# A change to a kernel

A Trainium2 kernel in raw Bass. Each change is traced through the code before it is run; then its result is given, and at the end why.

## The inputs

From the reference program:

~~~python
D_MODEL = 1024
BATCH = 1
SEQ = 512
DEPTH = 2
GRID_W = 64
CTX_LEN = 256
N_MIXERS = 2
N_MLA_LAYERS = (DEPTH + 1) // 2
N_CONV_LAYERS = DEPTH // 2
MLA_HEADS = 8
QK_NOPE = 128
QK_ROPE = 64
QK_DIM = QK_NOPE + QK_ROPE
V_DIM = 128
Q_LORA = 384
KV_LORA = 256
ROPE_FREQS = QK_ROPE // 4
ROPE_THETA = 10000.0
ATTN_SCALE = QK_DIM ** -0.5
Q_BLOCK = 128
CONV_WIDTH = 3
N_EXPERTS = 16
EC_CAPACITY = 2
D_EXPERT = 1024
EPS = 1e-6
ADA_INIT = 0.5
kernel_name = "hybrid_mla_shortconv_ecmoe_dit"
_drawn_inputs = setup_inputs
def setup_inputs(seed: int = 0) -> dict:
    key = jax.random.key(seed)
    ks = jax.random.split(key, 24)
    def nrm(k, shape, scale):
        return jax.random.normal(k, shape, jnp.float32) * scale
    return {
        "x": nrm(ks[0], (BATCH, SEQ, D_MODEL), 1.0),
        "c": nrm(ks[1], (BATCH, D_MODEL), 1.0),
        "ctx": nrm(ks[2], (BATCH, CTX_LEN, D_MODEL), 1.0),
        "c_ctx": nrm(ks[3], (D_MODEL,), 1.0),
        "norm_mix": 1.0 + nrm(ks[4], (DEPTH, D_MODEL), 0.1),
        "norm_ffn": 1.0 + nrm(ks[5], (DEPTH, D_MODEL), 0.1),
        "ada_w": nrm(ks[6], (DEPTH, D_MODEL, 6 * D_MODEL), ADA_INIT * D_MODEL ** -0.5),
        "ada_b": nrm(ks[7], (DEPTH, 6 * D_MODEL), 0.01),
        "mla_w_in": nrm(ks[8], (N_MLA_LAYERS, D_MODEL, Q_LORA + KV_LORA + QK_ROPE), D_MODEL ** -0.5),
        "mla_q_norm": 1.0 + nrm(ks[9], (N_MLA_LAYERS, Q_LORA), 0.1),
        "mla_w_qb": nrm(ks[10], (N_MLA_LAYERS, Q_LORA, MLA_HEADS * QK_DIM), Q_LORA ** -0.5),
        "mla_kv_norm": 1.0 + nrm(ks[11], (N_MLA_LAYERS, KV_LORA), 0.1),
        "mla_w_kvb": nrm(ks[12], (N_MLA_LAYERS, KV_LORA, MLA_HEADS * (QK_NOPE + V_DIM)), KV_LORA ** -0.5),
        "mla_q_gain": 1.0 + nrm(ks[13], (N_MLA_LAYERS, QK_DIM), 0.1),
        "mla_k_gain": 1.0 + nrm(ks[14], (N_MLA_LAYERS, QK_DIM), 0.1),
        "mla_w_out": nrm(ks[15], (N_MLA_LAYERS, MLA_HEADS * V_DIM, D_MODEL), (MLA_HEADS * V_DIM) ** -0.5),
        "conv_w_in": nrm(ks[16], (N_CONV_LAYERS, D_MODEL, 3 * D_MODEL), D_MODEL ** -0.5),
        "conv_w": nrm(ks[17], (N_CONV_LAYERS, CONV_WIDTH, D_MODEL), CONV_WIDTH ** -0.5),
        "conv_w_out": nrm(ks[18], (N_CONV_LAYERS, D_MODEL, D_MODEL), D_MODEL ** -0.5),
        "router_w": nrm(ks[19], (DEPTH, D_MODEL, N_EXPERTS), D_MODEL ** -0.5),
        "exp_w_gate": nrm(ks[20], (DEPTH, N_EXPERTS, D_MODEL, D_EXPERT), D_MODEL ** -0.5),
        "exp_w_up": nrm(ks[21], (DEPTH, N_EXPERTS, D_MODEL, D_EXPERT), D_MODEL ** -0.5),
        "exp_w_down": nrm(ks[22], (DEPTH, N_EXPERTS, D_EXPERT, D_MODEL), D_EXPERT ** -0.5),
    }
def setup_inputs(seed=0):
    import zlib
    import numpy as np
    out = dict(_drawn_inputs(seed))
    spreads = {}
    factors = {'ctx': 4.267,
     'ada_b': 3.113,
     'mla_q_norm': 8.0,
     'mla_kv_norm': 5.673,
     'mla_q_gain': 8.0,
     'mla_k_gain': 8.0,
     'norm_ffn': 4.217}
    for name, (base, spread) in spreads.items():
        noise = np.random.default_rng([zlib.crc32(name.encode()), seed]).standard_normal(out[name].shape)
        drawn = base * np.exp(spread * noise) if base else spread * noise
        out[name] = __import__('jax').numpy.asarray(drawn.astype(out[name].dtype))
    for name, factor in factors.items():
        out[name] = (out[name] * factor).astype(out[name].dtype)
    return out
~~~

## The kernel

This version passes the check below. Parts that the changes do not touch are left out, as marked.

~~~python
from contextlib import ExitStack
import numpy as np
import concourse.bass as bass
from concourse import mybir
F32 = mybir.dt.float32
U32 = mybir.dt.uint32
ALU = mybir.AluOpType
ACT = mybir.ActivationFunctionType
AX = mybir.AxisListType
P = 128
BANK = 512
GRID_W = 64
# ... lines 13 to 15 left out
class Chain:
    def __init__(self, eng, sem):
        self.eng, self.sem, self.n = eng, sem, 0
    def link(self, ins):
        self.n = self.n + 1
        ins.then_inc(self.sem, 1)
        self.eng.wait_ge(self.sem, self.n)
def wait(eng, sem, n):
    if not (isinstance(n, int) and n <= 0):
        eng.wait_ge(sem, n)
def build(nc, x, c, ctx, c_ctx, norm_mix, norm_ffn, ada_w, ada_b, mla_w_in, mla_q_norm, mla_w_qb,
          mla_kv_norm, mla_w_kvb, mla_q_gain, mla_k_gain, mla_w_out, conv_w_in, conv_w, conv_w_out,
          router_w, exp_w_gate, exp_w_up, exp_w_down, ident_in, rope_in, tok_in, out):
    _, T, D = x.shape
    CX = ctx.shape[1]
    KEYS = CX + T
    KC = D // P
# ... lines 33 to 37 left out
    NOPE = P
    ROPE = QK - NOPE
    RF = ROPE // 4
    HEADS = mla_w_qb.shape[2] // QK
    PAIRS = HEADS // 2
    LAT = mla_w_in.shape[2]
    VD = mla_w_kvb.shape[2] // HEADS - NOPE
    E, FF = exp_w_gate.shape[1], exp_w_gate.shape[3]
    CAP = EC_CAPACITY * T // E
    SCALE = float(QK) ** -0.5
    HALF = D // 2
    SCR = KEYS // 2
# ... lines 50 to 56 stand in the diff
        def sb(name, cols, dt=F32, rows=P):
            return es.enter_context(nc.sbuf_tensor(name, [rows, cols], dt))[:, :]
        def sem(name):
            return es.enter_context(nc.semaphore(name))
        R = [sb(f"ring{n}", KC * FF) for n in range(3)]
        W = sb("work", 24576)
        PS = es.enter_context(nc.psum_tensor("ps", [P, 8, BANK], F32))
        def view(t, lo, *dims):
            n = int(np.prod(dims))
            v = t[:, lo:lo + n]
            if len(dims) == 2:
                v = v.rearrange("p (a b) -> p a b", b=dims[1])
            if len(dims) == 3:
                v = v.rearrange("p (a b c) -> p a b c", b=dims[1], c=dims[2])
            return v
# ... lines 72 to 77 left out
        cond_T = view(sb("cond_T", KC * 32), 0, KC, 32)
        eps = sb("eps", 1)
        ones = sb("ones", 1)
        ada_part = [sb(f"ada_part{n}", BANK) for n in range(2)]
        junk = W[:, 20480:20480 + D]
# ... lines 83 to 110 left out
        rows_in = view(W, 12288, NT, D)
# ... lines 112 to 114 left out
        kvtoks = [view(t, lo, NT, 2 * (NOPE + VD)) for t, lo in ((R[1], 4096), (W, 12288))]
# ... lines 116 to 121 left out
        first_ada = [view((R[0], W)[u // 2], (u % 2) * 2 * GROUP, 2, GROUP) for u in range(FIRST_LOADS)]
        w_in = view(R[2], 0, KC, LAT)
        hT = view(R[1], 0, KC, KEYS)
        junk_in = view(R[1], 6144, D)
        pT = [view(R[0], j * 3072, NT, T) for j in range(2)]
        pT_both = R[0][:, 0:6144].rearrange("p (j a b) -> p j a b", j=2, b=T)
        sqq = view(R[0], 6144, XT, QK)
        sqk = view(R[0], 6144, NT, NOPE)
        q_rot = view(R[0], 7680, XT, 2 * ROPE)
        rtmp = [R[0][:, 6912 + m * 256:7168 + m * 256] for m in range(3)] + [R[1][:, 7936:8192]]
# ... lines 132 to 140 stand in the diff
        SLOT_AT = [(W, 0), (W, SLOT), (W, 2 * SLOT), (R[1], SLOT), (R[0], 0), (R[0], SLOT), (R[1], 0), (R[2], 0), (R[2], SLOT), (W, 20480)]
        ORDER = [list(range(10)), [7, 8, 0, 1, 2, 4, 3, 6, 5, 9]]
        SLOTS = len(SLOT_AT)
        slot_rows = [view(t, lo, 4, FF) for t, lo in SLOT_AT]
        slot_cols = [view(t, lo, KC, HALF) for t, lo in SLOT_AT]
# ... lines 146 to 151 left out
        def loads_of(L, n):
# ... lines 153 to 156 left out
            return before + sum(slot_of(0, m) == sl for m in range(CHUNKS)) + (sl in CONV_SLOT.values()) + (sl in OUT_SLOT)
        def last_use(sl):
            return max(m for m in range(CHUNKS) if slot_of(0, m) == sl)
        def conv_loads(sl):
            return 1 + sum(slot_of(0, m) == sl for m in range(CHUNKS))
        hT1 = slot_cols[HT1_SLOT]
        xnc = view(W, 16384, XT, D)
# ... lines 164 to 181 left out
        def halves_of(u):
# ... lines 183 to 185 left out
            lo, hi = slice(0, KC // 2), slice(KC // 2, KC)
# ... lines 187 to 199 left out
        acc = view(W, 12288, XT, D)
        mo_tmp = view(W, 18432, HALF)
        xT = [view(t, lo, D) for t, lo in ((W, 16384), SLOT_AT[HT1_SLOT])]
        xnt = [view(t, lo + D, D) for t, lo in ((W, 16384), SLOT_AT[HT1_SLOT])]
# ... lines 204 to 210 left out
        cond_in, vec_in, misc_in = sem("cond_in"), sem("vec_in"), sem("misc_in")
        rows_in_s = [sem("ctx_in"), sem("x_in")]
        win_in, whead_in = [sem("win_in0"), sem("win_in1")], sem("whead_in")
        mixw_in = [sem("mla_out_in")]
        xres_in = sem("xres_in")
        half_in = [sem(f"half_in{n}") for n in range(3)]
        slot_in = [sem(f"slot_in{n}") for n in range(SLOTS)]
        silu_c, consts, setup_T, setup_out = (sem(n) for n in ("silu_c", "consts", "setup_T", "setup_out"))
        std_in, xn_in, inT, inT_a, inT_d = (sem(n) for n in ("std_in", "xn_in", "inT", "inT_a", "inT_d"))
        ada_in = [sem(f"ada_in{u}") for u in range(4)]
# ... lines 221 to 227 stand in the diff
            "lat_done", "lat_a", "lat_d", "lat_std", "lat_n", "latT", "latT_d", "krot_ready"))
        proj, proj_a, proj_d, sq_ready, ss_ready, std_ready, rk_ready, kn_ready, krs_ready = (sem(n) for n in (
            "proj", "proj_a", "proj_d", "sq_ready", "ss_ready", "std_ready", "rk_ready", "kn_ready", "krs_ready"))
        qg_ready, qrot_d, qrot_p, trn, trn_a, trn_d = (sem(n) for n in (
            "qg_ready", "qrot_d", "qrot_p", "trn", "trn_a", "trn_d"))
        s_done, nmax, exp_done, p_norm, pT_done, pT_a, pT_d, pv_done, oT_ready = (sem(n) for n in (
            "s_done", "nmax", "exp_done", "p_norm", "pT_done", "pT_a", "pT_d", "pv_done", "oT_ready"))
        dve_step, act_step, pool_step = sem("dve_step"), sem("act_step"), sem("pool_step")
        conv_mm, p1_copied, joined = (sem(n) for n in ("conv_mm", "p1_copied", "joined"))
        h_summed, w_summed, z_ready, x_final = (sem(n) for n in ("h_summed", "w_summed", "z_ready", "x_final"))
        out_stored, w_scaled = sem("out_stored"), sem("w_scaled")
        def layer_sems(*names):
            return [[sem(f"{n}{L}") for L in range(2)] for n in names]
        mo_done, x_new, xT_a, xT_d, part_ps, affT_sb = layer_sems("mo_done", "x_new", "xT_a", "xT_d", "part_ps", "affT_sb")
        sq, r_ok, xn_ready, xT_ps = (sem(n) for n in ("sq", "r_ok", "xn_ready", "xT_ps"))
        part_ok, lg_done, lg_neg, lg_exp, lg_aff, affT_ps = (sem(n) for n in (
            "part_ok", "lg_done", "lg_neg", "lg_exp", "lg_aff", "affT_ps"))
        xn_st0, xn_st1 = layer_sems("xn_st0_", "xn_st1_")
        cst_ps, cst_ok, slots_f, slots_T, slots_ready = (sem(n) for n in ("cst_ps", "cst_ok", "slots_f", "slots_T", "slots_ready"))
        (used, half_used, tok_ok, xs_in0, xs_in1, xs_T, xs_mod, silu_ok, hid_ok, hid_T, hidT_ok,
         y_ok, pick_ok, spread, added) = layer_sems(
            "used", "half_used", "tok_ok", "xs_in0_", "xs_in1_", "xs_T", "xs_mod",
            "silu_ok", "hid_ok", "hid_T", "hidT_ok", "y_ok", "pick_ok", "spread", "added")
        TILES = [CT + t for t in range(XT)] + list(range(CT))
# ... lines 252 to 267 stand in the diff
            lo = (q // 4) * HALF + q % 4
            return rows[:, lo:lo + HALF - 3:4]
        def nth(t, h):
# ... lines 271 to 278 left out
        def _(sp):
            sp.dma_start(rows_in[:, 0:CT, :], ctx[0].rearrange("(t p) d -> p t d", p=P)).then_inc(rows_in_s[0], 16)
            sp.dma_start(rows_in[:, CT:NT, :], x[0].rearrange("(t p) d -> p t d", p=P)).then_inc(rows_in_s[1], 16)
            for u in range(FIRST_LOADS):
                if u == FIRST_LOADS - 1:
                    sp.wait_ge(vec_in, 16 * 11)
                sp.dma_start(first_ada[u], ada_w[0, 2 * u * P:(2 * u + 2) * P, 0:GROUP].rearrange("(k p) n -> p k n", p=P)
                             ).then_inc(ada_in[u], 16)
# ... lines 287 to 289 left out
            def load_mix_bias(L):
                sp.dma_start(gate_mix, ada_b[L:L + 1, 2 * D:3 * D].to_broadcast([P, D])).then_inc(misc_in, 16)
            def load_ffn_bias(L):
                for h in range(2):
                    sp.dma_start(gate_ffn[64 * h:64 * h + 64, :],
                                  ada_b[L:L + 1, 5 * D + HALF * h:5 * D + HALF * (h + 1)].to_broadcast([64, HALF])
# ... lines 296 to 306 left out
            def load_slice(k):
                sp.dma_start(ada_slice[k % 3], ada_w[0, k * P:(k + 1) * P, 2 * D:4 * D]).then_inc(ada_in[k % 3], 16)
            sp.wait_ge(ada_main, FIRST_LOADS)
# ... lines 310 to 313 left out
            for k in range(3, KC):
                sp.wait_ge(slice_added, k - 2)
                load_slice(k)
            sp.wait_ge(lat_done, NT)
            def load_gate(L, h):
# ... lines 319 to 328 stand in the diff
                                     ada_w[:, m * P:(m + 1) * P, 4 * D:5 * D].rearrange("l p n -> p l n")).then_inc(ada_in[m % 4], 16)
                    sp.wait_ge(slice_added, 2 * KC - 1)
                    load_gate(0, 0)
# ... lines 332 to 350 stand in the diff
                src = w[L, n // 6][half * HALF:(half + 1) * HALF, :].rearrange("(p m) n -> p m n", m=4)
                if n in SPLIT:
                    sp.dma_start(dst[:, 0:2, :], src[:, 0:2, :]).then_inc(half_in[n - SLOTS], 16)
                    sp.wait_ge(used[L], n - SLOTS + 1)
                    sp.dma_start(dst[:, 2:4, :], src[:, 2:4, :]).then_inc(slot_in[slot_of(L, n)], 16)
                else:
                    sp.dma_start(dst, src).then_inc(slot_in[slot_of(L, n)], 16)
            def load_ring(L):
                for n in range(SLOTS, CHUNKS):
                    if n in SPLIT:
                        sp.wait_ge(half_used[L], n - SLOTS + 1)
                    else:
# ... lines 363 to 378 stand in the diff
            sp.wait_ge(mo_done[0], 2 * XT)
            load_chunk(0, 6)
            sp.wait_ge(x_new[0], 2 * XT)
            load_mix_bias(1)
            load_chunk(0, 8)
            load_ring(0)
            def load_conv(m, h):
                sl = CONV_SLOT[m, h]
                sp.dma_start(slot_cols[sl], conv_w_in[0, :, m * D + h * HALF:m * D + (h + 1) * HALF].rearrange("(k p) n -> p k n", p=P)
# ... lines 388 to 402 left out
            load_chunk(1, 0)
            sp.wait_ge(gate_added, 2 * KC)
            load_chunk(1, 1)
# ... lines 406 to 408 left out
            load_chunk(1, 5)
            sp.wait_ge(z_ready, 2 * KC // 2)
            load_ffn_bias(1)
            load_chunk(1, 9)
            sp.wait_ge(mo_done[1], nth(XT - 1, 0))
            load_chunk(1, 7)
            sp.wait_ge(mo_done[1], 2 * XT)
            load_chunk(1, 8)
# ... lines 417 to 419 left out
            load_chunk(1, 6)
# ... lines 421 to 426 left out
        def _(pe):
            mm, tr = nc.tensor.matmul, nc.tensor.transpose
            def ada_slices(bank, src, k0, first, last_k):
                for kk in range(2):
                    for g in range(4):
                        last = mm(PS[32 * g:32 * g + 32, bank, :], cond_T[:, k0 + kk, :], src[:, kk, g * BANK:(g + 1) * BANK],
                                  start=first and kk == 0, stop=last_k and kk == 1)
                return last
# ... lines 435 to 442 stand in the diff
                last.then_inc(ada_main, 1)
            def gate_sum(L, acc_w, bank):
                pe.wait_ge(gate_added, KC * (L + 1))
                for h in range(2):
                    last = mm(PS[64 * h:64 * h + 64, bank, :], ones.to_broadcast([P, 64]), acc_w[:, h * HALF:(h + 1) * HALF],
                              start=True, stop=True)
                last.then_inc(gate_mm, 1)
            def ada_collect(c):
                first = GROUPS[c][0][1]
                sums = ada_part[c % 2]
# ... lines 453 to 489 left out
            pe.wait_ge(ada_rows, 1)
# ... lines 491 to 493 left out
            def low_rank(n):
# ... lines 495 to 504 left out
                for b, lo, hi in cuts:
                    for k in range(KC):
                        if n == 0 and lo == 0:
# ... lines 508 to 510 left out
                        last = mm(PS[:, b, 0:hi - lo], hT[:, k, j * P:(j + 1) * P], w_in[:, k, lo:hi],
# ... lines 512 to 528 left out
                if n >= 1:
                    low_rank_T(n - 1)
            pe.wait_ge(latT_d, XT)
# ... lines 532 to 538 stand in the diff
                    if UNIT_AT[i + 1] <= n < UNIT_AT[i + 2]:
                        pe.wait_ge(proj_d, 5 * (i + 2))
                        pe.wait_ge(unit_added, n)
# ... lines 542 to 548 stand in the diff
                    if n >= 1:
                        pe.wait_ge(oT_ready, 2 * n - 2)
                        wait(pe, pT_a, 8 * (n - 1) + 2 * (min(s, 7) // 2))
                    wait(pe, proj_a, 5 * n + s // 2)
                else:
                    if n >= 1:
                        pe.wait_ge(unit_added, units)
                    if n == 3 and s == 0:
                        pe.wait_ge(ada_rows, 3)
                    wait(pe, proj_d, 5 * n + s // 2)
# ... lines 559 to 567 left out
            def turn(n, groups):
# ... lines 569 to 575 left out
                for g in groups:
                    if g == 0:
                        pe.wait_ge(proj_a, 5 * n + 2)
                        pe.wait_ge(proj_d, 5 * n + 2)
# ... lines 580 to 603 left out
            def pair(i):
                kv = kvtoks[i % 2]
                u = UNIT_AT[i + 1]
                ahead = i + 1 < PAIRS
                def scores(t):
                    if t == 0:
# ... lines 610 to 612 left out
                        if i == 0:
                            pe.wait_ge(unit_added, UNITS_IN[0])
# ... lines 615 to 624 left out
                def probs_T(t):
                    for n, (b, parts) in enumerate(PT_PARTS):
                        pe.wait_ge(p_norm, 8 * i + 2 * t + 1 + max(j for j, q in parts))
                        if n == 1:
                            wait(pe, pT_d, 4 * i + t)
                            pe.wait_ge(trn_d, 4 * i + (5 if t == XT - 1 and ahead else 4))
                        elif n == 2:
# ... lines 632 to 635 left out
                            elif t == 0:
                                pe.wait_ge(unit_added, UNIT_AT[PAIRS] + 2)
                            else:
                                pe.wait_ge(pT_a, 8 * i + 2 * t)
                        else:
                            wait(pe, pT_a, 8 * i + 2 * t)
                            pe.wait_ge(trn_a, 4 * i + (6 if t == XT - 1 and ahead else 4))
# ... lines 643 to 660 left out
                if ahead:
# ... lines 662 to 673 left out
                    project(i + 1, 6, u)
                    project(i + 1, 7, u)
                    project(i + 1, 8, u)
# ... lines 677 to 688 stand in the diff
                    turn(i + 1, range(3, 8))
                    if i == 2:
                        pe.wait_ge(trn_a, 4 * i + 8)
                        ada_collect(2)
                    values(1)
                else:
                    unit(u)
                    unit(u + 1)
                    scores(1)
                    probs_T(0)
# ... lines 699 to 708 stand in the diff
            project(0, 0, 0)
            project(0, 1, 0)
            low_rank_T(NT - 1)
            project(0, 2, 0)
            project(0, 3, 0)
            pe.wait_ge(latT_d, NT)
# ... lines 715 to 727 stand in the diff
                pair(i)
            def mixer_out(L):
                if L == 0:
                    pe.wait_ge(mixw_in[0], 16)
                    pe.wait_ge(unit_added, UNITS)
# ... lines 733 to 749 left out
                def rows(t, h):
# ... lines 751 to 753 left out
                    elif L == 0:
                        pe.wait_ge(pT_a, 8 * PAIRS)
                        pe.wait_ge(pT_d, XT * PAIRS)
# ... lines 757 to 789 left out
                        pe.wait_ge(affT_sb[L], t)
                    tr(PS[0:E, 7, 0:P], aff[:, t, :], ident).then_inc(affT_ps, 1)
                def tile(t):
# ... lines 793 to 798 stand in the diff
                    if t == 0:
                        fold_constant()
# ... lines 801 to 806 left out
                    rows(t, 0)
# ... lines 808 to 814 left out
                rows(1, 1)
# ... lines 816 to 820 left out
                rows(2, 0)
# ... lines 822 to 825 left out
                rows(3, 0)
# ... lines 827 to 829 left out
                rows(2, 1)
# ... lines 831 to 835 left out
                rows(3, 1)
# ... lines 837 to 840 left out
                if L == 0:
                    pe.wait_ge(pT_a, 8 * PAIRS)
# ... lines 843 to 848 stand in the diff
                    gate_sum(1, gate_mix, GATE_BANK)
                pe.wait_ge(slots_f, L + 1)
                tr(PS[:, 7, 0:E], lists[L][3], ident[0:E, 0:E])
                tr(PS[:, 7, E:2 * E], lists[L][4], ident[0:E, 0:E]).then_inc(slots_T, 1)
            def experts(L):
# ... lines 854 to 862 left out
                def halves(bank, lhsT, n0):
                    for j in range(2):
                        n = n0 + j
                        sl = slot_of(L, n)
                        for m in range(4):
# ... lines 868 to 871 left out
                            elif m == 0 or m == 2 and n in SPLIT:
# ... lines 873 to 931 left out
            def conv_product(u, q):
# ... lines 933 to 935 left out
                lo, hi, t0, t1 = slice(0, KC // 2), slice(KC // 2, KC), slice(0, T // 2), slice(T // 2, T)
# ... lines 937 to 946 left out
                for k in range(KC // 2):
                    if n == 0 and k % 2 == 0:
                        pe.wait_ge(inT_d, 8 + k + 2)
                    ins = mm(PS[:, bank_of(u, q), 0:T // 2], left[:, k, :], right[:, k, :], start=k == 0, stop=k == KC // 2 - 1)
                ins.then_inc(conv_mm, 1)
# ... lines 952 to 986 left out
        def _(act):
# ... lines 988 to 998 left out
            for lo, src in vecs:
                act.dma_start(vec_rows[lo:lo + src.shape[0], :], src).then_inc(vec_in, 16)
# ... lines 1001 to 1012 left out
            f(stat[:, 8:8 + NT], stat[:, 0:NT], ACT.Sqrt, bias=eps, scale=1.0 / D).then_inc(std_in, 1)
            act.wait_ge(ada_main, FIRST_LOADS)
            f(ada_part[0], PS[:, ADA_BANK, :], ACT.Copy).then_inc(ada_rows, 1)
# ... lines 1016 to 1041 left out
            def square_q(n, m):
                act.wait_ge(proj_a, 5 * n + 1 + m)
                act.wait_ge(proj_d, 5 * n + 1 + m)
                wait(act, ss_ready, 4 * n + m)
                f(sqq, qtok[:, 2 * m:2 * m + 2, :].rearrange("p t (h n) -> p (t h) n", h=2), ACT.Square).then_inc(sq_ready, 1)
            def square_k(n, m):
                act.wait_ge(proj_a, 5 * n + 3 + 2 * m)
                act.wait_ge(proj_d, 5 * n + 4 + m)
# ... lines 1050 to 1055 left out
            def take_T(n, g):
                act.wait_ge(trn, 8 * n + g + 1)
                if g == 0:
                    ins = f(qT[:, 0, :], PS[:, 4, :], ACT.Copy, scale=gqk)
                elif g == 2:
                    ins = f(qTr, PS[:, 4, :], ACT.Copy)
                elif g == 4:
                    ins = f(kT[:, 1, 0:BANK], PS[:, 4, :], ACT.Copy)
                else:
                    ins = f(kTr[:, 0:BANK], PS[:, 4, :], ACT.Copy)
                ins.then_inc(trn_a, 1)
            def pair(i):
                ahead = i + 1 < PAIRS
# ... lines 1069 to 1131 left out
            def router_part(L):
                def deviation(t):
# ... lines 1134 to 1136 left out
                    f(stat[:, 8 + t:9 + t], stat[:, t:t + 1], ACT.Sqrt, bias=eps, scale=1.0 / D).then_inc(sq, 1)
# ... lines 1138 to 1182 left out
            for t in range(XT):
                act.wait_ge(added[0], XT * (E - 1) + t + 1)
                own.link(f(junk, acc[:, t, :], ACT.Square, accum_out=stat[:, t:t + 1]))
                f(stat[:, 8 + t:9 + t], stat[:, t:t + 1], ACT.Sqrt, bias=eps, scale=1.0 / D).then_inc(x_final, 1)
# ... lines 1187 to 1200 left out
        def _(dve):
            v = nc.vector
            own = Chain(dve, dve_step)
            v.memset(cond_T, 0.0).then_inc(consts, 1)
# ... lines 1205 to 1212 left out
            v.tensor_copy(cond_T[:, :, 0:2], PS[:, 7, 0:2 * KC].rearrange("p (r k) -> p k r", r=2)).then_inc(setup_out, 1)
# ... lines 1214 to 1250 left out
            for g in range(1, KC, 2):
                dve.wait_ge(inT, g + 1)
                v.tensor_scalar(hT[:, g, CX:KEYS], PS[:, T_BANKS[g % 6], :], scl[0][0][:, g, 0:1], modv[0][0][:, 0, g, 0:1],
                                ALU.mult, ALU.add).then_inc(inT_d, 1)
# ... lines 1255 to 1287 left out
            def add_slice(k):
                dve.wait_ge(ada_in[k % 3], 16 * (k // 3 + 2))
                if k == 0:
                    ins = v.tensor_scalar(ada_acc, ada_slice[0], cond_T[:, 0, 0:1], None, ALU.mult)
                else:
                    dve.wait_ge(slice_added, k)
                    ins = v.scalar_tensor_tensor(out=ada_acc, in0=ada_slice[k % 3], scalar=cond_T[:, k, 0:1], in1=ada_acc,
                                                 op0=ALU.mult, op1=ALU.add)
                ins.then_inc(slice_added, 1)
# ... lines 1297 to 1309 left out
            def turn_krot():
# ... lines 1311 to 1322 left out
                own.link(v.tensor_tensor(r4[:, :, :, 1, :], tm[0], tm[1], ALU.add))
                v.tensor_copy(krot[:, CT:NT, :], kraw[:, CT:NT, :]).then_inc(krot_ready, 1)
                dve.wait_ge(krot_ready, 1)
            def take(n, s):
                dve.wait_ge(proj, 10 * n + s + 1)
                dst = qtok[:, s, :] if s < XT else kvtoks[n % 2][:, s - XT, :]
                v.tensor_copy(dst, PS[:, 7, 0:dst.shape[1]]).then_inc(proj_d, 1)
            def add_part(k, half):
                cols = slice(half * GROUP // 2, (half + 1) * GROUP // 2)
                rows = part_w[k % 4][:, cols]
                if half == 0:
                    dve.wait_ge(ada_in[k % 4], 16 * part_loads(k))
                    wait(dve, slice_added, KC + k)
                if k == 0:
                    ins = v.tensor_scalar(rows, rows, cond_T[:, 0, 0:1], None, ALU.mult)
                else:
                    ins = v.scalar_tensor_tensor(out=rows, in0=rows, scalar=cond_T[:, k, 0:1], in1=part_w[(k - 1) % 4][:, cols],
# ... lines 1340 to 1345 stand in the diff
                    dve.wait_ge(gate_in[k // 4], 16 * (L + 1))
                if k == 0:
                    ins = v.tensor_scalar(rows, rows, cond_T[:, 0, 0:1], None, ALU.mult)
                else:
                    dve.wait_ge(gate_added, KC * L + k)
                    ins = v.scalar_tensor_tensor(out=gate_mix if L == 1 and k == KC - 1 else rows, in0=rows, scalar=cond_T[:, k, 0:1],
                                                 in1=gate_w[(k - 1) // 4][:, (k - 1) % 4, :], op0=ALU.mult, op1=ALU.add)
                ins.then_inc(gate_added, 1)
            def take_gate(L, bank):
                dve.wait_ge(gate_mm, L + 1)
                v.tensor_tensor(gate_ffn, PS[:, bank, :], gate_ffn, ALU.add)
            def add_unit(n):
                c, kp = unit_of(n)
                sums = ada_part[c % 2]
                dve.wait_ge(unit_mm, n + 1)
                if kp == 0:
                    dve.wait_ge(ada_sum, c - 1)
                    ins = v.tensor_copy(sums, PS[:, UNIT_BANK[n], :])
                else:
                    dve.wait_ge(unit_added, n)
                    ins = v.tensor_tensor(sums, PS[:, UNIT_BANK[n], :], sums, ALU.add)
                ins.then_inc(unit_added, 1)
            q8 = qtok.rearrange("p t (h n) -> p (t h) n", h=2)
            qr = q8[:, :, NOPE:QK]
            def sum_q(n, m):
                dve.wait_ge(sq_ready, 4 * n + m + 1)
                v.tensor_reduce(smal[:, 12 + 4 * m:16 + 4 * m], sqq, AX.X, ALU.add).then_inc(ss_ready, 1)
# ... lines 1373 to 1383 left out
            def sum_k(n, m):
# ... lines 1385 to 1387 left out
                v.tensor_tensor(ss.rearrange("p (t h) -> p t h", h=2), ss.rearrange("p (t h) -> p t h", h=2),
                                stat[:, 32 + 3 * m:35 + 3 * m].unsqueeze(2).to_broadcast([P, 3, 2]), ALU.add).then_inc(ss_ready, 1)
            def scale(n):
# ... lines 1391 to 1393 left out
                kk = kvtoks[n % 2].rearrange("p t (h n) -> p (t h) n", h=2)[:, :, 0:NOPE]
                v.tensor_tensor(kk, kk, smal[:, 32:44].unsqueeze(2).to_broadcast([P, 2 * NT, NOPE]), ALU.mult).then_inc(kn_ready, 1)
                own.link(v.tensor_scalar(smal[:, 52:60], smal[:, 44:52], -SCALE, None, ALU.mult))
                own.link(v.tensor_scalar(smal[:, 44:52], smal[:, 44:52], SCALE, None, ALU.mult))
            def take_T(n, g):
                dve.wait_ge(trn, 8 * n + g + 1)
                if g == 1:
                    ins = v.tensor_scalar(qT[:, 1, :], PS[:, 5, :], gqk, None, ALU.mult)
                elif g == 3:
                    ins = v.tensor_copy(kT[:, 0, 0:BANK], PS[:, 5, :])
                elif g == 5:
                    ins = v.tensor_copy(kT[:, :, BANK:KEYS], PS[:, 5, :].rearrange("p (a b) -> p a b", a=2))
                else:
                    ins = v.tensor_copy(kTr[:, BANK:KEYS], PS[:, 5, 0:KEYS - BANK])
                ins.then_inc(trn_d, 1)
            def pair(i):
                u = UNIT_AT[i + 1]
                ahead = i + 1 < PAIRS
# ... lines 1412 to 1421 left out
                def take_pT(t):
                    dve.wait_ge(pT_done, 12 * i + 3 * t + 2)
# ... lines 1424 to 1429 stand in the diff
                            add_part(k, 1)
                    if i == 2 and t < 3:
# ... lines 1432 to 1437 left out
                    if ahead and t == 0:
                        take(i + 1, 0)
                    if not ahead and t == 0:
# ... lines 1441 to 1445 left out
                    if ahead and t == 0:
                        sum_q(i + 1, 0)
                    if ahead and t == 1:
                        take(i + 1, 2)
                        sum_q(i + 1, 1)
                    if ahead and t == 2:
                        take(i + 1, 4)
# ... lines 1453 to 1460 stand in the diff
                    take(i + 1, 8)
                    if i == 1:
                        dve.wait_ge(ada_main, FIRST_LOADS + 2)
                        v.tensor_copy(ada_part[0], PS[:, 7, :]).then_inc(ada_rows, 1)
                    if UNITS_IN[i + 1]:
# ... lines 1466 to 1472 left out
                if ahead:
# ... lines 1474 to 1484 left out
            dve.wait_ge(ada_main, FIRST_LOADS + 1)
            v.tensor_copy(ada_part[1], PS[:, ADA_BANK, :]).then_inc(ada_rows, 1)
# ... lines 1487 to 1489 left out
            ada_take(1)
            take(0, 8)
# ... lines 1492 to 1498 stand in the diff
            for i in range(PAIRS):
                pair(i)
            def router_part(L):
# ... lines 1502 to 1507 left out
                def add_mix(t, h):
                    cols = slice(h * HALF, (h + 1) * HALF)
# ... lines 1510 to 1516 left out
                    v.tensor_tensor(row, prod, row, ALU.add).then_inc(x_new[L], 1)
# ... lines 1518 to 1520 left out
                def take_xT(t):
                    dve.wait_ge(xT_ps, 2 * XT * L + nth(t, 1))
                    v.tensor_copy(xT[L][:, HALF:D], PS[:, 5, :]).then_inc(xT_d[L], 1)
# ... lines 1524 to 1558 left out
                    weigh(t)
                    take_gates(t)
                add_mix(0, 0)
# ... lines 1562 to 1567 stand in the diff
                chain(0)
                add_mix(1, 1)
                take_xT(1)
# ... lines 1571 to 1592 left out
                rev = slice(CAP - 1, None, -1)
# ... lines 1594 to 1620 left out
            def experts(L):
# ... lines 1622 to 1639 left out
                def add_rows(e, r):
                    dve.wait_ge(spread[L], 2 * e + r + 1)
                    for t in (2 * r, 2 * r + 1):
                        row = acc[:, t, :].rearrange("p (a b) -> p a b", a=2)
                        b = 4 + 2 * (t % 2)
                        v.tensor_tensor(row, PS[:, b:b + 2, :], row, ALU.add).then_inc(added[L], 1)
# ... lines 1646 to 1663 left out
            def add_last(L, t):
# ... lines 1665 to 1667 left out
                v.tensor_tensor(row, PS[:, b:b + 2, :], row, ALU.add).then_inc(added[L], 1)
# ... lines 1669 to 1674 left out
            def take_conv(half):
                for g in range(KC // 2):
                    dve.wait_ge(inT, 12 + 4 * half + g // 2 + 1)
                    v.tensor_scalar(hT1[:, g, half * T // 2:(half + 1) * T // 2],
                                    PS[:, 4 * half + g // 2, (g % 2) * T // 2:(g % 2 + 1) * T // 2],
                                    scl[1][0][:, g, 0:1], modv[1][0][:, 0, g, 0:1], ALU.mult, ALU.add).then_inc(inT_d, 1)
# ... lines 1681 to 1691 left out
            def row_sums():
                T1, T2, T4 = h_sums
                lo, hi, t0, t1 = slice(0, KC // 2), slice(KC // 2, KC), slice(0, T // 2), slice(T // 2, T)
                dve.wait_ge(inT_d, 16)
                v.tensor_tensor(T1, hT1[:, lo, t1], hT1[:, lo, t0], ALU.subtract).then_inc(h_summed, 1)
# ... lines 1697 to 1699 left out
                v.tensor_tensor(hT1[:, lo, t1], hT1[:, hi, t1], hT1[:, lo, t1], ALU.subtract).then_inc(h_summed, 1)
# ... lines 1701 to 1709 left out
            def join(u):
                m, (a, b) = PART[u % 3], tiles_of(u)
                t0, t1 = slice(0, T // 2), slice(T // 2, T)
                rows = [u_pad[:, n, 1:T + 1] if m == 2 else c_sb[:, n, :] for n in range(2)]
                prod = {q: PS[:, bank_of(u, q), 0:T // 2] for q in LATE}
                def c11():
                    dve.wait_ge(conv_mm, product_no(u, "P2"))
                    dve.wait_ge(p1_copied, u + 1)
                    v.tensor_tensor(rows[0][:, t0], prod["P2"], p1_sb[:, u % 2, :], ALU.add).then_inc(joined, 1)
# ... lines 1719 to 1722 left out
                v.tensor_tensor(u2_sb, prod["P6"], p1_sb[:, u % 2, :], ALU.add).then_inc(joined, 1)
# ... lines 1724 to 1727 left out
                v.tensor_tensor(u3_sb, prod["P7"], u2_sb, ALU.add).then_inc(joined, 1)
                dve.wait_ge(conv_mm, product_no(u, "P5"))
                dve.wait_ge(joined, join_no(u, "U3"))
                v.tensor_tensor(rows[1][:, t1], prod["P5"], u3_sb, ALU.add).then_inc(joined, 1)
                v.tensor_tensor(u4_sb, prod["P5"], u2_sb, ALU.add).then_inc(joined, 1)
# ... lines 1733 to 1737 left out
                v.tensor_tensor(rows[1][:, t0], prod["P4"], u3_sb, ALU.add).then_inc(joined, 1)
# ... lines 1739 to 1746 left out
                v.tensor_tensor(rows[0][:, t1], prod["P3"], u4_sb, ALU.add).then_inc(joined, 1)
# ... lines 1748 to 1782 left out
        def _(pool):
# ... lines 1784 to 1786 left out
            def pair(i):
# ... lines 1788 to 1794 left out
                g.tensor_tensor(o5[:, :, :, 1, :], t8[0], t8[1], ALU.add).then_inc(qrot_p, 1)
# ... lines 1796 to 1821 left out
            pool.wait_ge(ada_out, len(GROUPS))
# ... lines 1823 to 1854 left out
~~~

## The check

Each version is built for the chip and then run in the instruction-level simulator with its race detector on. The run must end, and the outputs must be finite and agree with the reference within bounds. A version can fail by a data race, a semaphore race, a deadlock, NaN or inf, wrong values, a read of memory that it has not written, or a refusal by the build. The simulator fills memory that was never written with NaN and refuses most reads of bytes that still belong to an earlier tile.

## Change 1, to the kernel above

~~~diff
--- before.py
+++ after.py
@@ -50,7 +50,7 @@
     GROUP = 4 * BANK
     FIRST_LOADS = 4
     GROUPS = [((0, 0), (0, 1)), ((0, 2), (0, 3)), ((0, 4), (1, 4)), ((1, 0), (1, 1)), ((1, 2), (1, 3))]
-    UNITS = (len(GROUPS) - 3) * KC // 2
+    UNITS = 6
     assert VD == P and D == FF == 2 * BANK and T == BANK and CAP * 2 == P and D == KC * P and LAT == QL + KVL + ROPE
     es = ExitStack()
     with es:
@@ -132,9 +132,10 @@
         oT = view(R[1], 0, HEADS, T)
         kr_s = view(R[1], 7168, NT, 2 * ROPE)
         mla_out = [view(R[2], h * KC * BANK, KC, BANK) for h in range(2)]
-        ada_buf = [view(R[2], h * 2 * GROUP, 2, GROUP) for h in range(2)]
+        ada_buf = [view(t, lo, 2, GROUP) for t, lo in ((R[2], 0), (R[2], 2 * GROUP), (R[1], 0))]
         ada_acc = R[0][:, 0:GROUP]
         ada_slice = [R[0][:, m * GROUP:(m + 1) * GROUP] for m in (1, 2, 3)]
+        late_w = [view(W, n * GROUP, GROUP) for n in range(4)]
         part_w = [view(R[2], n * GROUP, GROUP) for n in range(4)]
         gate_w = [view(R[2], h * 4 * D, 4, D) for h in range(2)]
         SLOT = 4 * FF
@@ -221,7 +222,7 @@
         unit_mm, unit_added, out_half_in = (sem(n) for n in ("unit_mm", "unit_added", "out_half_in"))
         slice_added = sem("slice_added")
         gate_in, gate_added, gate_mm = [sem("gate_in0"), sem("gate_in1")], sem("gate_added"), sem("gate_mm")
-        unit_in = [sem("unit_in0"), sem("unit_in1")]
+        unit_in = [sem("unit_in0"), sem("unit_in1"), ada_in[3]]
         ada_main, ada_rows, ada_sum, ada_out, mod_ready = (sem(n) for n in (
             "ada_main", "ada_rows", "ada_sum", "ada_out", "mod_ready"))
         lat_done, lat_a, lat_d, lat_std, lat_n, latT, latT_d, krot_ready = (sem(n) for n in (
@@ -252,16 +253,18 @@
         T_BANKS = [0, 1, 3, 6, 4, 5]
         ADA_BANK = 2
         LAT_BANKS = [4, 2]
-        UNITS_IN = [2, 0, 0, 1, 5]
+        UNITS_IN = [3, 0, 0, 0, 3]
         UNIT_AT = [sum(UNITS_IN[:n]) for n in range(len(UNITS_IN))]
-        GATE_AT = UNITS_IN[0]
-        UNIT_BANK = [2, 0, 7] + [7, 6, 7, 7, 7]
+        UNIT_BANK = [2, 0, 1, 7, 6, 7]
+        UNIT_BUF = [0, 1, 2, 0, 1, 1]
         PT_PARTS = [(4, [(0, 0), (0, 1), (0, 2), (0, 3)]), (5, [(0, 4), (0, 5), (1, 4), (1, 5)]),
                     (6, [(1, 0), (1, 1), (1, 2), (1, 3)])]
         assert sum(UNITS_IN) == UNITS == len(UNIT_BANK)
         PART_AT = {(0, 0): 0, (0, 1): 1, (0, 2): 2, (1, 0): 6, (1, 1): 7}
         def part_loads(k):
-            return (4, 4, 3, 1)[k % 4] + k // 4 + 1
+            return (4, 4, 3, 3)[k % 4] + k // 4 + 1
+        def unit_loads(n):
+            return 32 * sum(UNIT_BUF[m] == UNIT_BUF[n] for m in range(n + 1)) + 16 * (UNIT_BUF[n] == 2)
         def unit_of(n):
             return 3 + n // (KC // 2), n % (KC // 2)
         def quarter(rows, q):
@@ -319,10 +322,10 @@
                 sp.dma_start(gate_w[h], ada_w[L, 4 * h * P:4 * (h + 1) * P, 5 * D:6 * D].rearrange("(k p) n -> p k n", p=P)
                              ).then_inc(gate_in[h], 16)
             for n in range(UNITS):
-                if n == GATE_AT:
+                if n == 3:
                     for m in range(KC):
                         if m < 4:
-                            sp.wait_ge(unit_mm, m // 2 + 1)
+                            sp.wait_ge(unit_mm, (1, 1, 2, 3)[m])
                         else:
                             sp.wait_ge(slice_added, KC + m - 2)
                         sp.dma_start(part_w[m % 4].rearrange("p (l n) -> p l n", l=2),
@@ -332,19 +335,19 @@
                     sp.wait_ge(ada_main, FIRST_LOADS + 2)
                     load_gate(0, 1)
                     sp.wait_ge(gate_added, 5)
-                elif n == GATE_AT + 1:
+                elif n == 4:
                     sp.wait_ge(gate_mm, 1)
-                elif n >= 2:
-                    sp.wait_ge(unit_mm, n - 1)
+                elif n == 5:
+                    sp.wait_ge(unit_mm, n)
                 c, kp = unit_of(n)
                 (L, lo), (other, _) = GROUPS[c]
                 for kk in range(2):
-                    rows, buf = slice((2 * kp + kk) * P, (2 * kp + kk + 1) * P), ada_buf[n % 2][:, kk, :]
+                    rows, buf = slice((2 * kp + kk) * P, (2 * kp + kk + 1) * P), ada_buf[UNIT_BUF[n]][:, kk, :]
                     if L == other:
-                        sp.dma_start(buf, ada_w[L, rows, lo * D:lo * D + GROUP]).then_inc(unit_in[n % 2], 16)
+                        sp.dma_start(buf, ada_w[L, rows, lo * D:lo * D + GROUP]).then_inc(unit_in[UNIT_BUF[n]], 16)
                     else:
                         sp.dma_start(buf.rearrange("p (l n) -> p l n", l=2), ada_w[:, rows, lo * D:(lo + 1) * D].rearrange("l p n -> p l n")
-                                     ).then_inc(unit_in[n % 2], 16)
+                                     ).then_inc(unit_in[UNIT_BUF[n]], 16)
             def load_chunk(L, n):
                 w, half = (exp_w_gate, exp_w_up, exp_w_down)[n % 6 // 2], n % 2
                 dst = slot_rows[slot_of(L, n)]
@@ -363,16 +366,19 @@
                         sp.wait_ge(used[L], n - SLOTS + 1)
                     load_chunk(L, n)
             sp.wait_ge(proj, 10 * PAIRS)
-            load_chunk(0, 0)
-            load_chunk(0, 1)
+            for m in range(4):
+                sp.dma_start(late_w[m], ada_w[1, (4 + m) * P:(5 + m) * P, 2 * D:4 * D]).then_inc(ada_in[m], 16)
             for h, done in ((0, mixw_in[0]), (1, out_half_in)):
-                sp.wait_ge(unit_mm, UNITS - 1 + h)
+                sp.wait_ge(unit_mm, (4, 6)[h])
                 sp.dma_start(mla_out[h], mla_w_out[0, :, h * BANK:(h + 1) * BANK].rearrange("(k p) n -> p k n", p=P)
                              ).then_inc(done, 16)
             sp.wait_ge(pv_done, HEADS)
             sp.dma_start(acc, x[0].rearrange("(t p) d -> p t d", p=P)).then_inc(xres_in, 16)
             sp.wait_ge(krs_ready, PAIRS)
-            for n in (2, 3, 4, 5, 9):
+            for n in (2, 3, 4, 5):
+                load_chunk(0, n)
+            sp.wait_ge(ada_main, FIRST_LOADS + 3)
+            for n in (0, 1, 9):
                 load_chunk(0, n)
             sp.wait_ge(mo_done[0], nth(XT - 1, 0))
             load_chunk(0, 7)
@@ -435,8 +441,8 @@
             def ada_product(u):
                 pe.wait_ge(ada_in[u], 16)
                 ada_slices(ADA_BANK, first_ada[u], 2 * u, u == 0, u == FIRST_LOADS - 1).then_inc(ada_main, 1)
-            def slices_sum(c, acc_w, bank):
-                pe.wait_ge(slice_added, c * KC)
+            def slices_sum(slices, acc_w, bank):
+                pe.wait_ge(slice_added, slices)
                 for g in range(4):
                     last = mm(PS[32 * g:32 * g + 32, bank, :], ones.to_broadcast([P, 32]), acc_w[:, g * BANK:(g + 1) * BANK],
                               start=True, stop=True)
@@ -532,7 +538,7 @@
             pe.wait_ge(whead_in, 32)
             pe.wait_ge(ada_out, 1)
             def unit(n):
-                pe.wait_ge(unit_in[n % 2], 32 * (n // 2 + 1))
+                pe.wait_ge(unit_in[UNIT_BUF[n]], unit_loads(n))
                 if n == 1:
                     pe.wait_ge(ada_out, 2)
                 for i in range(PAIRS - 1):
@@ -542,7 +548,7 @@
                 if n >= UNIT_AT[PAIRS]:
                     pe.wait_ge(oT_ready, 2 * PAIRS - 2)
                     pe.wait_ge(unit_added, n - 1 if n == UNIT_AT[PAIRS] + 1 else n)
-                ada_slices(UNIT_BANK[n], ada_buf[n % 2], 2 * unit_of(n)[1], True, True).then_inc(unit_mm, 1)
+                ada_slices(UNIT_BANK[n], ada_buf[UNIT_BUF[n]], 2 * unit_of(n)[1], True, True).then_inc(unit_mm, 1)
             def project(n, s, units):
                 b = 7 - s % 2
                 if s % 2:
@@ -677,12 +683,12 @@
                     project(i + 1, 9, u)
                     if i == 1:
                         pe.wait_ge(proj_d, 5 * (i + 2))
-                        slices_sum(2, part_w[3], 7)
+                        slices_sum(2 * KC, part_w[3], 7)
                     if UNITS_IN[i + 1]:
                         unit(u)
                     turn(i + 1, range(0, 3))
                     if i == 2:
-                        pe.wait_ge(unit_added, u + 1)
+                        pe.wait_ge(proj_d, 5 * (i + 2))
                         gate_sum(0, gate_w[1][:, 3, :], 7)
                     values(0)
                     probs_T(3)
@@ -699,10 +705,8 @@
                     unit(u + 2)
                     scores(2)
                     probs_T(1)
-                    unit(u + 3)
                     scores(3)
                     probs_T(2)
-                    unit(u + 4)
                     values(0)
                     probs_T(3)
                     values(1)
@@ -715,13 +719,13 @@
             for s in range(4, 8):
                 project(0, s, 0)
                 if s == 5:
-                    slices_sum(1, ada_acc, ADA_BANK)
+                    slices_sum(KC, ada_acc, ADA_BANK)
             pe.wait_ge(ada_rows, 2)
             ada_collect(1)
             project(0, 8, 0)
             project(0, 9, 0)
             turn(0, range(0, 3))
-            for n in range(2):
+            for n in range(UNITS_IN[0]):
                 unit(n)
             turn(0, range(3, 8))
             for i in range(PAIRS):
@@ -793,6 +797,9 @@
                     product(t, 0, range(0, 4))
                     if t == 0:
                         constant()
+                        if L == 0:
+                            pe.wait_ge(unit_added, UNITS)
+                            slices_sum(2 * KC + 4, late_w[3], 7)
                     else:
                         rows(t - 1, 1)
                     product(t, 0, range(4, 8))
@@ -843,6 +850,7 @@
                     pe.wait_ge(pT_d, XT * PAIRS)
                     pe.wait_ge(unit_added, UNITS)
                     pe.wait_ge(sq, XT)
+                    pe.wait_ge(ada_rows, 4)
                     ada_collect(PAIRS - 1)
                     ada_collect(PAIRS)
                 else:
@@ -1340,6 +1348,15 @@
                                                  op0=ALU.mult, op1=ALU.add)
                 if half == 1:
                     ins.then_inc(slice_added, 1)
+            def add_late(m):
+                dve.wait_ge(ada_in[m], 16 * (part_loads(4 + m) + 1))
+                if m == 0:
+                    ins = v.tensor_scalar(late_w[0], late_w[0], cond_T[:, 4, 0:1], None, ALU.mult)
+                else:
+                    dve.wait_ge(slice_added, 2 * KC + m)
+                    ins = v.scalar_tensor_tensor(out=late_w[m], in0=late_w[m], scalar=cond_T[:, 4 + m, 0:1], in1=late_w[m - 1],
+                                                 op0=ALU.mult, op1=ALU.add)
+                ins.then_inc(slice_added, 1)
             def add_gate(L, k):
                 rows = gate_w[k // 4][:, k % 4, :]
                 if k % 4 == 0:
@@ -1424,6 +1441,8 @@
                     v.tensor_copy(pT_both[:, :, 4:6, t * P:(t + 1) * P],
                                   PS[:, 5, :].rearrange("p (j a b) -> p j a b", j=2, a=2)).then_inc(pT_d, 1)
                 for t in range(XT):
+                    if i == PAIRS - 1 and t == 0:
+                        add_late(0)
                     if i == 1 and t == 0:
                         for k in (3, 4, 5):
                             add_part(k, 0)
@@ -1453,8 +1472,10 @@
                         turn_q(i + 1)
                     if (i, t) in PART_AT:
                         add_part(PART_AT[i, t], 1)
-                    if not ahead:
+                    if not ahead and t < 2:
                         add_unit(u + t + 1)
+                    if not ahead and t < 3:
+                        add_late(t + 1)
                 if ahead:
                     take(i + 1, 6)
                     sum_k(i + 1, 0)
@@ -1492,7 +1513,7 @@
             take_T(0, 1)
             sum_k(0, 1)
             scale(0)
-            for n in range(2):
+            for n in range(UNITS_IN[0]):
                 add_unit(n)
             for g in (3, 5, 7):
                 take_T(0, g)
@@ -1562,6 +1583,9 @@
                 dve.wait_ge(cst_ps, 2 * L + 2)
                 v.tensor_copy(lg_const, PS[:, 6, 2 * P + E:2 * P + 2 * E]).then_inc(cst_ok, 1)
                 add_mix(0, 1)
+                if L == 0:
+                    dve.wait_ge(ada_main, FIRST_LOADS + 3)
+                    v.tensor_tensor(ada_part[0], PS[:, 7, :], ada_part[0], ALU.add).then_inc(ada_rows, 1)
                 take_xT(0)
                 root(0)
                 add_mix(1, 0)
~~~

### Trace

1. The hunks in order.
- `UNITS` becomes 6.
- `ada_buf` gains R[1][0:4096]. `late_w` is W[0:8192] in four parts of 2048 columns.
- `unit_in[2]` aliases `ada_in[3]`.
- `UNITS_IN`, `UNIT_BANK`, `UNIT_BUF`, `part_loads` and `unit_loads` change.
- SP: part loads wait `unit_mm` 1,1,2,3, and units 3, 4 and 5 get new waits. Late slices go out after `proj`. `mla_out` waits `unit_mm` 4 and 6. Chunks 0, 1 and 9 move behind `ada_main` 7.
- PE: `slices_sum` takes a count, `unit` uses new buffers, `gate_sum` waits `proj_d`, units u+3 and u+4 go, three units come first, a third `slices_sum` goes to bank 7 in `mixer_out`, and a wait on `ada_rows` 4 is added.
- DVE: `add_late` is new, `add_unit` runs for t < 2, and an add into `ada_part[0]` is new.

2. Does the split of the product cover every row? `unit_of(n)` gives group 3, kp 0 to 3 for units 0 to 3, and group 4, kp 0 and 1 for units 4 and 5. Group 4 is layer 1, columns 2D:4D, rows 0:4P. The late loads take `ada_w[1, (4+m)P:(5+m)P, 2D:4D]`, scaled by `cond_T[:, 4+m, 0:1]`. All eight slices appear once. `ones` writes the same sum to 32 rows of each group, so row 32g is right for c. Row 32g+1 belongs to `c_ctx`; the existing slice sum for group 1 gives it the same c-only sum, and the layer 1 context values have no visible reader.

3. Semaphore counts on `ada_in`, in units of 16. Index 0: first load 1, slices 0, 3, 6 make 4, parts 0 and 4 make 6, late 0 makes 7. `part_loads(4)+1` = 4+1+1+1 = 7. Index 1 is 1+3+2+1 = 7, again matching. Index 2: 1+2+2+1 = 6 against 3+1+1+1 = 6. Index 3: 1, unit 2's two DMAs make 3, part 3 makes 4, part 7 makes 5, late 3 makes 6. `unit_loads(2)` = 32+16 = 48, `part_loads(3)` = 4, `part_loads(7)` = 5, and the late wait is 6. All agree.

4. Can part 3's 16 complete unit 2's wait for 48? Part 3 waits `unit_mm` 3, which unit 2's matmul raises. Can late 3 meet part 7's wait? SP has passed `ada_main` 6, which follows `slice_added` 16. Neither mix-up is possible. Plain unit sums: unit 3 waits 64 on index 0; units 1, 4, 5 wait 32, 64, 96 on index 1.

5. R[2] reuse. Parts 0 and 1 cover buffer 0, free at `unit_mm` 1. Parts 2 and 3 cover buffer 1, waiting 2 and 3. Unit 3 refills buffer 0 after `gate_added` 5: slice 4's add has read `gate_w[0][3]`. Unit 4 fills buffer 1 after `gate_mm` 1. Unit 5 refills it after `unit_mm` 5, when unit 4 has read it. `mla_out[0]` takes buffer 0 after unit 3 (4), `mla_out[1]` after unit 5 (6). Every overwrite is behind its reader.

6. R[1][0:4096] held `hT` until `low_rank` finished; `sp.wait_ge(lat_done, NT)` precedes the load. `kvtoks[0]` starts at 4096. The next visible owner is `oT`, written after pair 0's `values`, issued on PE after unit 2. The skill page on TensorE says that matmuls complete in program order, so `pv_done` follows unit 2's read. Other aliases of this range, if any, are in lines left out.

7. PSUM. Unit 2 uses bank 1 before `scores`, which for i == 0 waits `unit_added` 3. Units 3, 4, 5 use banks 7, 6, 7: unit 5 waits `unit_added` 5, so unit 3 has left bank 7. `probs_T(0)` on bank 6 waits `UNIT_AT[PAIRS] + 2` = 5, unit 4's evacuation. `gate_sum(0)` on bank 7 waits `proj_d` 20, past `take(3, 8)`; no unit now sits between. `UNIT_AT` is [0,3,3,3,3], so `project` waits at most 3, already met.

8. Does `add_late(0)` at the head of pair 3 deadlock DVE? It needs SP past unit 5's load, so `unit_mm` 5. PE reaches unit 4 after unit 3, needing `oT_ready` 6 and `unit_added` 3. The unit loads need `gate_added` 5 and `gate_mm` 1, from pair 2. `oT_ready` 6 concerns pair 2's outputs; the lines that raise it are left out. If those needed a DVE result of pair 3 after this point, a ring would close, but no printed line shows that. Later, `take_pT(0)` needs the second part only, which is issued before PE's bank 6 wait on `unit_added` 5, and `add_unit(4)` stands before `take_pT(0)` on DVE, without circularity.

9. W[0:8192]. The late loads stand under `proj` 40, the same guard chunks 0 and 1 had. `add_late(m)` waits `slice_added` 2KC+m: 17, 18, 19 for m = 1, 2, 3, so each read of `late_w[m-1]` follows its write. The final count is 20, PE's wait. Chunks 0 and 1 overwrite only after `ada_main` 7, raised by the matmul that read `late_w[3]`; `ada_main` goes 4, 5, 6, 7.

10. The new DVE add reads `ada_part[0]`, last written by `add_unit(5)` on DVE. The skill page on VectorE says that the pipeline drain does not make a same-engine read-after-write safe. Here DVE waits `ada_main` 7, and PE raised it after `unit_added` 6, so the write is complete. It has one PSUM input and an SBUF input, fp32, which is legal. `ada_rows` goes to 4 and `ada_collect(4)` reads index 0 only then.

11. Bank 7 in `mixer_out`: the sum is issued after `constant()`, whose result DVE reads from bank 6; the visible later bank 7 users are `affT` and the slot transposes. Transpose 0 needs affinities that come from `chain(0)`, after the new read in DVE order. DVE asks for `ada_main` 7 after `add_mix(0, 1)`, whereas PE produces it inside `tile(0)`, early. SP's wait for it stands behind the `mla_out` and `acc` loads, so PE is not starved.

12. Weighing up: counts, buffers and banks agree at every printed place. The riskiest new access is the read and rewrite of `ada_part[0]` with bank 7, closed by `dve.wait_ge(ada_main, FIRST_LOADS + 3)` behind `pe.wait_ge(unit_added, UNITS)`. The residual doubt is step 8's `oT_ready` ring and hidden users of bank 7. A pass is the forecast.

Verdict before the run: it passes the check (chance of passing: 73 in 100).

### Result

The version passed the check. It also gave the right result on a Trainium2 chip.

## Why change 1 passed

A near version failed with a semaphore race:

~~~text
SemaphoreRace: SP (I-102) increments semaphore 135:ada_in3 from 48 to 64 and is not ordered after PE (I-889)'s wait for it >= 48, which can be met by SP (I-93) (incremented it to 32), SP (I-94) (incremented it to 48) and also by SP (I-94) (incremented it to 48) and this update: on hardware the wait may pass after either.
~~~

From that version to this one:

~~~diff
--- before.py
+++ after.py
@@ -326,5 +326,5 @@
                     for m in range(KC):
                         if m < 4:
-                            sp.wait_ge(unit_mm, m // 2 + 1)
+                            sp.wait_ge(unit_mm, (1, 1, 2, 3)[m])
                         else:
                             sp.wait_ge(slice_added, KC + m - 2)
~~~

The place where this could most easily have broken is `ada_in[3]`, which `unit_in = [..., ada_in[3]]` makes shared between unit 2's two loads and the part loads. Its value is 16 after the first load, then 32 and 48 with unit 2's two DMAs. `unit(2)` on PE waits for `unit_loads(2)` = 32 + 16 = 48. Part 3 then raises the semaphore to 64.

The kept line is `sp.wait_ge(unit_mm, (1, 1, 2, 3)[m])`. For m = 3 it waits for 3, and only unit 2's matmul raises `unit_mm` to 3, after PE has passed its wait for 48.

The near version had `m // 2 + 1`, which is 1, 1, 2, 2, so only m = 3 differs. With 2, part 3 could be issued once unit 1 was done. The message names SP (I-102) taking `ada_in3` from 48 to 64, not ordered after PE (I-889)'s wait for 48.

The message gives the deciding rule: an increment that can also meet a wait must be ordered after it, or after the increments that the wait counted. The Trainium skill's page on DMA gives the reason on hardware: two DMAs in flight that share one semaphore can fill a count before the earlier one has landed. What the near version does on a chip is not run.

The trace in hindsight. The forecast was right. Step 4 decided it: it asks whether part 3's 16 can complete unit 2's wait for 48 and closes with `unit_mm` 3, the very value the near version lacked. Step 3's totals recount correctly: 7, 7, 6 and 6 increments of 16 on the four `ada_in` semaphores. Steps 2, 6, 8 and 11 rest partly on left-out lines. The pass rules out the `oT_ready` ring feared in step 8 and, in the simulator, a fault from a hidden user of bank 7; the chip result was also right.

To carry over. When a load is moved onto a semaphore that other DMAs already increment, check that the next increment is issued only after something proving that the earlier wait was passed, such as a count raised by the instruction behind that wait, or that the increments which that wait counted have been made.
